# A change to a kernel

A Trainium2 kernel in raw Bass. Each change is traced through the code before it is run; then its result is given, and at the end why.

## The inputs

From the reference program:

~~~python
D_MODEL = 1024
BATCH = 1
SEQ = 512
DEPTH = 1
GRID_W = 64
CTX_LEN = 256
SSD_EXPAND = 2
D_INNER = SSD_EXPAND * D_MODEL
SSD_HEADDIM = 64
SSD_HEADS = D_INNER // SSD_HEADDIM
SSD_GROUPS = 4
SSD_STATE = 128
SSD_CONV = 5
SSD_CHUNK = 128
D_BC = SSD_GROUPS * SSD_STATE
D_XBC = D_INNER + 2 * D_BC
POOL_WINDOWS = (2, 4, 8, 16)
POOL_WIDTH = D_MODEL
POOL_GROUPS = len(POOL_WINDOWS)
POOL_GROUP_DIM = POOL_WIDTH // POOL_GROUPS
IN_SPLITS = (D_INNER, D_INNER + D_XBC, D_INNER + D_XBC + 2 * SSD_HEADS,
             D_INNER + D_XBC + 2 * SSD_HEADS + POOL_WIDTH)
IN_COLS = IN_SPLITS[-1] + 2 * D_MODEL
MOE_GROUPS = 4
MOE_EXPERTS_PER_GROUP = 8
MOE_EXPERTS = MOE_GROUPS * MOE_EXPERTS_PER_GROUP
MOE_TOP_K = 2
D_EXPERT = 512
MOE_BLOCK = 256
DEEPNORM_ALPHA = (2.0 * DEPTH) ** 0.25
DEEPNORM_BETA = (8.0 * DEPTH) ** -0.25
NORM_EPS = 1e-5
HEAD_DIM = 64
ATTN_HEADS = 8
ATTN_WIDTH = ATTN_HEADS * HEAD_DIM
ROPE_DIM = HEAD_DIM // 4
ROPE_THETA = 500000.0
HG_HEADS = 4
def setup_inputs(seed=0):
    out = dict(first_inputs(seed))
    for name, value in second_inputs(seed + 1).items():
        if name != "x":
            out[name + "_2"] = value
    return out
def setup_inputs(seed=0):
    import zlib
    import numpy as np
    out = dict(_drawn_inputs(seed))
    spreads = {}
    factors = {'ctx': 3.192,
     'conv_b': 4.468,
     'd_skip': 3.529,
     'b_router_group': 4.961,
     'b_router_expert': 6.749,
     'ffn1_norm_2': 5.463,
     'mix_norm_2': 3.493,
     'q_norm_2': 8.0,
     'k_norm_2': 8.0,
     'hg_out_norm_2': 7.486,
     'ffn2_norm_2': 7.761}
    for name, (base, spread) in spreads.items():
        noise = np.random.default_rng([zlib.crc32(name.encode()), seed]).standard_normal(out[name].shape)
        drawn = base * np.exp(spread * noise) if base else spread * noise
        out[name] = __import__('jax').numpy.asarray(drawn.astype(out[name].dtype))
    for name, factor in factors.items():
        out[name] = (out[name] * factor).astype(out[name].dtype)
    return out
~~~

## The kernel

This version passes the check below. Parts that the changes do not touch are left out, as marked.

~~~python
from contextlib import ExitStack
import numpy as np
import concourse.bass as bass
from concourse import mybir
F32 = mybir.dt.float32
FR = mybir.dt.float32r
I32 = mybir.dt.int32
U32 = mybir.dt.uint32
ALU = mybir.AluOpType
ACT = mybir.ActivationFunctionType
AX = mybir.AxisListType
ALPHA = 2.0 ** 0.25
# ... lines 13 to 22 left out
_n = 0
for _name, _w in (("b_ada", 48), ("b_gate", 16), ("conv_w", 120), ("conv_b", 24), ("ssd_g", 16),
                  ("pool_scale", 8), ("ln1_g", 8), ("ln1_b", 8), ("ln2_g", 8), ("ln2_b", 8),
                  ("n1", 8), ("nm", 8), ("n2", 8), ("qn", 1), ("kn", 1), ("lb0", 4), ("lb1", 4),
                  ("hn", 1), ("cc", 16)):
    PC[_name] = _n
    _n += _w
NPC = _n
PR_DTB, PR_ALOG, PR_SKIP, PR_RB = 0, 64, 128, 160
NPR = 196
KM = {}
_n = 0
for _name in ("ident", "ones", "o1024", "o2048", "hb", "o128", "triU", "triL", "sU", "sL", "mF", "mB", "psw",
              "iota"):
    KM[_name] = _n
    _n += 128
KM["iotag"] = _n
_n += 32
KM["tok"] = _n
_n += 8
KM["aid"] = _n
_n += 8
KM["slot"] = _n
# ... lines 46 to 51 stand in the diff
NKM = _n
class Signal:
    def __init__(self, sem, counted, step=1):
        self.sem, self.counted, self.step = sem, counted, step
        self.n, self.at = 0, {}
    def next(self, key=None):
        self.n += self.step
        if key is not None:
            self.at[key] = self.n
        return self.sem, self.step
    def mark(self, key):
        self.at[key] = self.n
    def when(self, key):
        return self.sem, self.counted.get(key, 1)
# ... lines 66 to 70 left out
    def wait_ge(self, sem, value):
        if value > self.passed.get(sem.name, 0):
            self.e.wait_ge(sem, value)
            self.passed[sem.name] = value
# ... lines 75 to 78 left out
        self.of = {}
# ... lines 80 to 83 left out
        self.of[key] = i
        return self.banks[i]
    def give(self, key, signal, done):
        self.free.append((self.of[key], signal, done))
    def __getitem__(self, key):
        return self.banks[self.counted.get(key, 0)]
def resolve(I, key):
# ... lines 91 to 99 stand in the diff
        return w[:, 4 * key[2]:4 * key[2] + 4, c * 256:(c + 1) * 256]
    if name == "pm":
        return w[c][:, 2 * key[2]:2 * key[2] + 2, :]
    if name in ("pw", "wdt", "wr"):
        return w[:, c:c + 4, :] if name == "pw" else w[:, :, :]
    k0 = key[2] if len(key) > 2 else 0
    k1 = min(k0 + 1024, w.shape[2])
# ... lines 107 to 112 left out
        self.slot, self.before, self.half, self.half_before = [], [], [], []
# ... lines 114 to 116 left out
        self.split, self.at, self.limit = 0, 0, len(self.keys)
        for e, (what, key, _kind) in enumerate(events):
# ... lines 119 to 159 left out
        self.pe_out, self.dve_out, self.act_out = pe_out, dve_out, act_out
# ... lines 161 to 163 left out
        self.n, self.key, self.hi, self.lo = n, key, hi, lo
class Weights:
    def __init__(self, nc, I, source, slots, halves, events, loads, w_hi, w_lo, pe_out):
        self.nc, self.I, self.source, self.slots, self.halves = nc, I, source, slots, halves
# ... lines 168 to 170 left out
    def raw(self, slot, shape):
        w = shape[1] * shape[2]
        return self.slots[slot][:, 0:w].rearrange("p (a b) -> p a b", a=shape[1])
    def take(self, pe, *key, kind="split"):
# ... lines 175 to 177 left out
        slot, half = (self.plan.slot[n], self.plan.half[n]) if self.plan.keys else (0, 0)
        shape = resolve(self.I, key).shape
        w = shape[1] * shape[2]
        if kind == "raw":
            pe.wait_ge(*self.loads[slot].when(n))
            return Tile(n, key, self.raw(slot, shape), None)
        pe.wait_ge(*self.w_lo.when(n))
        return Tile(n, key, *(self.halves[:, half, j, 0:w].rearrange("p (a b) -> p a b", a=shape[1]) for j in range(2)))
# ... lines 186 to 199 left out
    def load(self, sp, end):
        plan = self.plan
        while self.loaded < min(end, len(plan.keys)):
# ... lines 203 to 209 left out
            self.nc.sync.dma_start(self.raw(slot, source.shape), source).then_inc(*self.loads[slot].next(n))
# ... lines 211 to 215 left out
    def views(self, n):
        shape = resolve(self.I, self.plan.keys[n][0]).shape
        w = shape[1] * shape[2]
# ... lines 219 to 226 left out
    def hi(self, act, *key, taken=False):
        while self.hi_made < self.end(key, taken):
# ... lines 229 to 236 left out
            self.nc.scalar.activation(hi, raw, ACT.Copy).then_inc(*self.w_hi.next(n))
# ... lines 238 to 246 left out
def build(nc, I, outT, counted):
# ... lines 248 to 251 left out
    with ctx:
# ... lines 253 to 257 left out
        psum = Banks([ctx.enter_context(nc.psum_tensor(f"bank{i}", [128, 512], F32)) for i in range(8)],
                     counted.get("banks", {}))
        pe, dve, act, pool, sp = (Engine(e) for e in (nc.tensor, nc.vector, nc.scalar, nc.gpsimd, nc.sync))
        pe_out, dve_out, act_out, pool_out = (signal(n) for n in ("pe_out", "dve_out", "act_out", "pool_out"))
# ... lines 262 to 275 left out
        at = [0]
        def place(name, shape, dt=F32, off=None):
            w = 1
            for x in shape[1:]:
                w *= x
            o_ = at[0] if off is None else off
# ... lines 282 to 284 left out
            assert o_ + w <= WORDS, (name, o_ + w)
            return nc.alloc_sbuf_tensor_at(name, shape, dt, offset=base + 4 * o_)
        cur = [0]
        def here(name, shape, dt=F32):
            w = 1
            for x in shape[1:]:
                w *= x
            t_ = place(name, shape, dt, off=cur[0])
            cur[0] += (w + 7) // 8 * 8
            return t_
# ... lines 295 to 304 left out
        km = place("km", [128, NKM])
# ... lines 306 to 310 left out
        sm = place("sm", [128, 80])
# ... lines 312 to 318 left out
        TMP = [place(f"tmp{i}", [128, 512]) for i in range(6)]
# ... lines 320 to 349 left out
        CBT = here("CBT", [128, 512])
        XC = here("XC", [128, 2, 512])
        Bc = here("Bc", [128, 2, 128])
        ST = [here(f"ST{d}", [128, 512]) for d in range(2)]
# ... lines 354 to 359 stand in the diff
        TQ = [TMP[4], TMP[5]]
        ZB = [SQ2, RA]
        phase(W1)
        ACC = here("ACC", [128, 8, 512])
# ... lines 364 to 389 left out
        more = here("more", [128, NMORE, 1024])
# ... lines 391 to 421 left out
        def rc(*shape):
            w = 1
            for x in shape:
# ... lines 425 to 428 left out
            if len(shape) == 2:
                return v.rearrange("p (a b) -> p a b", a=shape[0])
            if len(shape) == 3:
                return v.rearrange("p (a b c) -> p a b c", a=shape[0], b=shape[1])
# ... lines 433 to 436 left out
        X, Y_, Q, R1, BL = rc(4, 2), rc(4, 2), rc(4, 2), rc(4, 2), rc(4, 2)
        PRD = rc(4, 2, 32)
        LE = rc(NOV, 32)
        SBA = rc(8, 128)
# ... lines 441 to 447 stand in the diff
        lw = sm[:, 16:40]
        dc = sm[:, 40:48]
        mm, transpose = nc.tensor.matmul, nc.tensor.transpose
        activation = nc.scalar.activation
        tensor_tensor, tensor_scalar = nc.vector.tensor_tensor, nc.vector.tensor_scalar
        scalar_tensor_tensor = nc.vector.scalar_tensor_tensor
        def K(name, w=128, p=128):
            return km[0:p, KM[name]:KM[name] + w]
        def C(name, i, w=1):
            return pc[:, PC[name] + i:PC[name] + i + w]
        def bc(ap, n):
            return ap.unsqueeze(2).to_broadcast([ap.shape[0], ap.shape[1], n])
# ... lines 460 to 463 left out
        def cols(i, n=1):
            return slice(i * 128, (i + n) * 128)
        ring = Weights(nc, I, lambda k: resolve(I, k),
                       [raw[:, i, :] for i in range(NRAW)] + [early[:, i, :] for i in range(NMORE)]
                       + [more[:, i, :] for i in range(NMORE)], HLB, counted.get("tiles", []),
                       w_load + w_early + w_more, w_hi, w_lo, pe_out)
        def prod(bank, parts, start=True, stop=True, ready=None):
# ... lines 471 to 478 left out
        def feature(bank, w, xh, xl, k0=0, n=8, **kw):
            return prod(bank, [(w.hi[:, k, :], w.lo[:, k, :], xh[:, k0 + k, :], xl[:, k0 + k, :]) for k in range(n)],
                        **kw)
        def pe_modulation(blocks):
            turns = psum.take(pe, ("turned", blocks[0]))
            mrow = TMP[0] if blocks[0] == 0 else FB[0]
            def turned(b):
# ... lines 486 to 502 stand in the diff
                        yield
                if b > blocks[0]:
                    turned(b - 1)
                psum.give(("mrow", b), act_out, ("mrow", b))
# ... lines 507 to 509 left out
        def pe_fill():
# ... lines 511 to 519 left out
            for c in range(4):
                ws = [ring.take(pe, "wu", c, a) for a in range(2)]
                for i in range(4):
                    bank = psum.take(pe, ("wu", c, i))
                    prod(bank[:, 0:256], [(HTh[:, k, cols(i)], HTl[:, k, cols(i)], ws[k // 4].hi[:, k % 4, :],
# ... lines 525 to 532 left out
        def pe_turn(key, srcs, signal, ready=None):
# ... lines 534 to 536 left out
            for j, src in enumerate(srcs):
                ins = transpose(bank[:, cols(j)], src, K("ident"))
            ins.then_inc(*pe_out.next(key))
            psum.give(key, signal, key)
        def pe_gate(g):
            for j in range(4):
# ... lines 543 to 545 left out
                for c in range(4):
                    ins = transpose(bank[:, cols(c)], Y[:, c, cols(j)], K("ident"))
# ... lines 548 to 563 left out
        def pe_scan(gap):
# ... lines 565 to 577 left out
            for i in range(6):
                ins = transpose(bank[:, i * 64:(i + 1) * 64], CA[0][0:64, cols(i)], K("ident", 64, 64))
# ... lines 580 to 587 left out
            for i in range(4):
                mm(v1[:, i, 0:32], K("triU"), aa[:, i, 0:32], start=True, stop=True)
                mm(v1[:, i, 32:64], K("triL"), aa[:, i, 32:64], start=True, stop=True)
                mm(v2[:, i, :], K("ones"), aa[:, i, :], start=True, stop=True)
            v3 = b2[:, 256:384].rearrange("p (t h) -> p t h", t=2)
            mm(v3[:, 0, 0:32], K("sL"), aa[:, 4, 0:32], start=True, stop=False)
            mm(v3[:, 0, 0:32], K("ones"), aa[:, 5, 0:32], start=False, stop=True)
            mm(v3[:, 1, 0:32], K("sL"), aa[:, 5, 0:32], start=True, stop=True)
            mm(v3[:, 0, 32:64], K("sU"), aa[:, 4, 32:64], start=True, stop=True)
            mm(v3[:, 1, 32:64], K("sU"), aa[:, 5, 32:64], start=True, stop=False)
            mm(v3[:, 1, 32:64], K("ones"), aa[:, 4, 32:64], start=False, stop=True).then_inc(*pe_out.next("acs"))
# ... lines 599 to 603 left out
            for i in range(4):
                ins = transpose(bank[0:64, cols(i)], acs[:, i, :], K("ident"))
            ins.then_inc(*pe_out.next("ats"))
            psum.give("ats", dve_out, "ats")
            def place_chunk(kind, xc):
                ca = CA[PLACE[xc]]
                done = act_out.when(("conv", xc))
                if kind != "c":
                    pe_turn(("turn", xc), [ca[:, cols(c)] for c in range(4)], act_out, done)
                    pe_turn(("turnc", xc), [ca[:, 514 + c * 128:642 + c * 128] for c in range(2)], dve_out)
            gating = iter(())
            for g in range(4):
# ... lines 616 to 637 left out
                for c in range(4):
                    ins = mm(bank[:, cols(c)], BT[:, cols(c)], CTt[:, cols(c)], start=True, stop=True)
# ... lines 640 to 653 left out
                for step in range(4):
                    cs_ = (step, 3 - step)
                    for d in range(2):
# ... lines 657 to 661 left out
                        mm(bank[:, :], CTt[:, cols(cs_[d])], ST[d][:, :], start=True, stop=True).then_inc(
# ... lines 663 to 677 left out
                for h in range(8):
# ... lines 679 to 686 left out
                    for c in range(4):
                        for d in range(2):
                            ins = mm(bank[:, c * 64:(c + 1) * 64], E4[h % 2][d][:, cols(c)], XD[h % 2][:, d, c, :],
# ... lines 690 to 695 left out
        def pe_statistics(i):
            bank = psum.take(pe, ("square", i))
            def sums():
                for j in range(4):
                    pe.wait_ge(*dve_out.when(("square", i, j)))
                    mm(bank[:, :], K("o1024"), TMP[2 + j % 2][:, :], start=(j == 0), stop=(j == 3)).then_inc(
# ... lines 702 to 704 left out
        def pe_norm(i):
            bank = psum.take(pe, ("mean", i))
            pe.wait_ge(*dve_out.when(("mean", i)))
            mm(bank[:, :], K("o1024"), SQ[:, :], start=True, stop=True).then_inc(*pe_out.next(("mean", i)))
# ... lines 709 to 713 left out
        def pe_branches(gating):
            pe_out.mark("scan")
            for n in range(2):
# ... lines 717 to 725 left out
                if n == 0:
# ... lines 727 to 730 left out
                    mm(bank[:, :], K("o2048"), SQ[:, :], start=True, stop=True).then_inc(*pe_out.next("yzsum"))
# ... lines 732 to 864 left out
        def pe_combine():
            for k in range(8):
                bank = psum.take(pe, ("yl", k))
                pe.wait_ge(*dve_out.when(("yl", 3)))
                for i in range(4):
                    ins = transpose(bank[:, cols(i)], YL[:, i, cols(k)], K("ident"))
# ... lines 871 to 910 left out
        def pe_qk():
            for n in range(10):
# ... lines 913 to 918 left out
                if 0 <= n - 1 < 8:
# ... lines 920 to 922 left out
                    mm(bank[:, :], K("hb"), TMP[m % 2][:, :], start=True, stop=True).then_inc(*pe_out.next(("qksum", m)))
                    psum.give(("qksum", m), act_out, ("ln", "qk", m))
                    psum.give(("qk", m), dve_out, ("qkn", m))
                if 0 <= n - 2 < 8:
# ... lines 927 to 929 left out
                    mm(bank[:, :], K("psw"), TMP[2 + m % 2][:, :], start=True, stop=True).then_inc(
# ... lines 931 to 933 left out
        def pe_vi():
            for nm in ("w2v", "w2i"):
                for c in range(2):
                    ws = [ring.take(pe, nm, c, a) for a in range(2)]
                    for i in range(4):
                        bank = psum.take(pe, (nm, c, i))
                        prod(bank[:, 0:256], [(HTh[:, k, cols(i)], HTl[:, k, cols(i)], ws[k // 4].hi[:, k % 4, :],
# ... lines 941 to 948 left out
        def pe_recurrence():
            for h in range(4):
# ... lines 951 to 971 left out
                for c in range(4):
                    ins = mm(bank[:, cols(c)], KD[:, cols(c)], QD[:, cols(c)], start=True, stop=True)
                ins.then_inc(*pe_out.next(("att", h)))
                psum.give(("att", h), dve_out, ("att", h))
                pe_turn(("kwt", h), [KW[:, cols(c)] for c in range(4)], act_out, dve_out.when(("kw", h)))
# ... lines 977 to 979 left out
                for c in range(8):
                    pp = slice(64 * (c % 2), 64 * (c % 2) + 64)
                    mm(b4[c % 2][:, cols(c // 2)], KWT[pp, c // 2, :], HV[pp, c // 2, cols(h)], start=True,
# ... lines 983 to 988 left out
                for c in range(4):
                    for j in range(2):
                        cj = 2 * c + j
                        cs = slice(cj * 64, (cj + 1) * 64)
                        pe.wait_ge(*dve_out.when(("carried", h, cj)))
                        mm(bank[:, cs], HV[:, c, cols(h)], ATT[:, cs], start=True, stop=False)
# ... lines 995 to 999 left out
                mm(bank[:, :], K("o128"), REC, start=True, stop=True).then_inc(*pe_out.next(("recsum", h)))
# ... lines 1001 to 1003 left out
        def pe_mix(squares):
# ... lines 1005 to 1008 left out
            turns = [pe_qk(), pe_vi()]
            for i in range(10):
                next(turns[0])
                if i in (2, 5):
                    next(turns[1])
                    next(turns[1])
            for _v in turns[1]:
                pass
            rec = pe_recurrence()
            for n in range(34):
                if n < 32:
                    h, qt = n // 4, n % 4
                    ps = slice(64 * (h % 2), 64 * (h % 2) + 64)
# ... lines 1022 to 1024 left out
                    mm(bank[:, 0:nk], QT[ps, h // 2, cols(qt)], KT[ps, h // 2, 0:nk], start=True, stop=True).then_inc(
                        *pe_out.next(("s", n)))
                    psum.give(("s", n), dve_out, ("s", n))
                if 0 <= n - 1 < 32:
# ... lines 1029 to 1032 left out
                    for k in range(m % 4 + 1):
                        ins = transpose(bank[:, cols(k)], PB[m % 3][:, cols(k)], K("ident"))
                    ins.then_inc(*pe_out.next(("pt", m)))
                    psum.give(("pt", m), act_out, ("pt", m))
                if 0 <= n - 2:
                    m = n - 2
                    h, qt = m // 4, m % 4
                    ps = slice(64 * (h % 2), 64 * (h % 2) + 64)
# ... lines 1041 to 1044 left out
                    for k in range(qt + 1):
                        ins = mm(bo[ps, cols(qt)], VV[:, k, h * 64:(h + 1) * 64], PT[m % 2][:, k, :],
# ... lines 1047 to 1064 left out
        def act_modulation(blocks):
            mrow = TMP[0] if blocks[0] == 0 else FB[0]
            for b in blocks:
# ... lines 1068 to 1070 left out
                if blocks[0]:
                    ring.hi(act, "wada", b, 3)
                act.wait_ge(*pe_out.when(("mrow", b, 3)))
                if b > blocks[0]:
# ... lines 1075 to 1081 stand in the diff
                act.wait_ge(*pe_out.when(key))
                act.wait_ge(*spilled[i].now())
                activation(FB[i][:, 0:w], psum[key][:, 0:w], ACT.Copy).then_inc(*act_out.next(key))
                act.wait_ge(*act_out.now())
# ... lines 1086 to 1101 left out
        def act_gate(g):
            for j in range(4):
# ... lines 1104 to 1110 left out
                activation(ZB[j % 2][:, :], ZB[j % 2][:, :], ACT.Silu).then_inc(*act_out.next(("zs", q)))
                act.wait_ge(*pool_out.when(("sq", q)))
                activation(YZT[j % 2][:, :], YZT[j % 2][:, :], ACT.Copy, scale=C("ssd_g", q)).then_inc(
# ... lines 1114 to 1117 left out
            for d in range(2):
                act.wait_ge(*dve_out.when(("seg", g, h, d)))
                activation(E4[h % 2][d][:, :], E4[h % 2][d][:, :], ACT.Exp).then_inc(*act_out.next(("dec", g, h, d)))
        def act_start():
# ... lines 1122 to 1128 stand in the diff
            for _m in act_modulation(range(4)):
                pass
            for k in range(8):
                act.wait_ge(*dve_out.when(("xm", k)))
                activation(HTh[:, k, :], XT[:, k, :], ACT.Copy).then_inc(*act_out.next(("ht", k)))
            ring.hi(act, "back", 0)
            for k in range(8):
                act.wait_ge(*dve_out.when(("cm", k)))
                activation(HCh[:, k, :], CTX[:, k, :], ACT.Copy).then_inc(*act_out.next(("hc", k)))
            act.wait_ge(*dve_out.when("pad"))
        def act_scan(gap):
# ... lines 1140 to 1142 left out
            activation(CA[0][0:64, 0:512], psum["dt"][0:64, :], ACT.Copy).then_inc(*act_out.next("dt"))
            act.wait_ge(*pe_out.when("dtc"))
            activation(CA[0][0:64, 512:768], psum["dtc"][0:64, 0:256], ACT.Copy).then_inc(*act_out.next("dtc"))
# ... lines 1146 to 1153 left out
            activation(sm[:, 0:64], pr[:, PR_ALOG:PR_ALOG + 64], ACT.Exp).then_inc(*act_out.next("alog"))
# ... lines 1155 to 1164 left out
            activation(ats[:, 0, :], psum["ats"][0:64, :], ACT.Copy).then_inc(*act_out.next("ats"))
            activation(oneh[:, :, 0], K("ident", 64, 64), ACT.Copy).then_inc(*act_out.next("oneh"))
            def place_chunk(g, kind, xc):
# ... lines 1168 to 1175 left out
                dst = XS[:, :, cols(q)] if kind == "x" else Bt[:, :, :]
                activation(dst, psum[("turn", xc)][:, :].rearrange("p (t n) -> p t n", t=4), ACT.Copy).then_inc(
# ... lines 1178 to 1180 left out
            for g in range(4):
                made = None
                for kind, xc in ORDER[g]:
# ... lines 1184 to 1188 left out
                    activation(CB[i][:, 2:514], psum[("conv", xc)][:, :], ACT.Copy).then_inc(*act_out.next(("in", xc)))
                    n = 512
                    if kind != "c":
                        n = 770
                        act.wait_ge(*pe_out.when(("convc", xc)))
                        activation(CB[i][:, 516:772], psum[("convc", xc)][:, 0:256], ACT.Copy).then_inc(
                            *act_out.next(("inc", xc)))
                    act.wait_ge(*dve_out.when(("tap", xc)))
                    activation(CA[i][:, 0:n], CA[i][:, 0:n], ACT.Silu).then_inc(*act_out.next(("conv", xc)))
# ... lines 1198 to 1205 left out
                activation(CBT[:, :], psum[("cb", g)][:, :], ACT.Copy).then_inc(*act_out.next(("cb", g)))
# ... lines 1207 to 1209 left out
                for d in range(2):
                    act.wait_ge(*pe_out.when(("state", g, d)))
                    activation(ST[d][:, :], psum[("state", g, d)][:, :], ACT.Copy).then_inc(
# ... lines 1213 to 1223 left out
        def act_rsqrt(key, out, bank, eps):
            activation(out, bank, ACT.Ln, bias=K(eps, 1)).then_inc(*act_out.next(("ln", *key)))
# ... lines 1226 to 1235 left out
        def act_branches(gating):
# ... lines 1237 to 1241 left out
            def u_hi(g):
                for m in range(2):
# ... lines 1244 to 1247 left out
                    activation(UU[g % 2][0][:, 2 * m:2 * m + 2, :], TMP[i][:, :].rearrange("p (a b) -> p a b", a=2),
                               ACT.Copy).then_inc(*act_out.next(("u", g, m)))
            for n in range(2):
                if n:
                    act.wait_ge(*pe_out.when("yzsum"))
                for k in range(8):
# ... lines 1254 to 1257 left out
                    activation(YH[:, k, :], TMP[i][:, :], ACT.Copy).then_inc(*act_out.next(("yh", n, k)))
                for c in range(8):
                    ring.hi(act, "wa", c, 1024 * n)
                    if n == 0:
                        act.wait_ge(*pe_out.when(("wa", 0, c)))
                        activation(ACC[:, c, :], psum[("wa", 0, c)][:, :], ACT.Copy).then_inc(
# ... lines 1264 to 1274 left out
            for s_ in range(5):
                if s_ < 4:
                    g = s_
                    ring.hi(act, "pm", g, 1, taken=True)
                    for j in range(2):
# ... lines 1280 to 1282 left out
                        activation(DD[g % 2][0][:, j, :], psum[("pm", g, j)][:, :], ACT.Copy).then_inc(
# ... lines 1284 to 1287 left out
                if s_:
# ... lines 1289 to 1291 left out
                    for m in range(2):
# ... lines 1293 to 1296 left out
                        activation(TMP[4 + m][:, :], psum[("pw", g, m)][:, :], ACT.Copy,
                                   scale=C("pool_scale", k)).then_inc(*act_out.next(("pw", g, m)))
                        act.wait_ge(*act_out.now())
                        activation(YPh[:, k, :], TMP[4 + m][:, :], ACT.Copy).then_inc(*act_out.next(("yp", k)))
                    if g % 2:
                        ring.hi(act, "pw", 2 * g - 2)
            for c in range(8):
                for half, name in enumerate(("ga", "gp")):
                    i = FETCH[(name, c)]
                    act.wait_ge(*fetched[i].when((name, c)))
                    activation(TMP[i][:, :], TMP[i][:, :], ACT.Sigmoid, bias=C("b_gate", 8 * half + c)).then_inc(
# ... lines 1308 to 1311 left out
            for k in range(8):
                activation(MGh[:, k, :], ACC[:, k, :], ACT.Copy).then_inc(*act_out.next(("mg", k)))
# ... lines 1314 to 1319 left out
            for k in range(8):
                act.wait_ge(*dve_out.when(("h2f", k)))
                activation(HTh[:, k, :], HF[:, k, :], ACT.Copy).then_inc(*act_out.next(("h2", k)))
            for k in range(8):
                activation(XT[:, k, :], XT[:, k, :], ACT.Identity, scale=C("ln1_g", k), bias=C("ln1_b", k)).then_inc(
                    *act_out.next(("ln1", k)))
        def act_router():
            ring.hi(act, "wr", 0)
            act.wait_ge(*pe_out.when("lg"))
            activation(LGT[:, :], psum["lg"][0:36, :], ACT.Copy).then_inc(*act_out.next("lg"))
            for i in range(4):
                for q in range(2):
                    act.wait_ge(*pe_out.when(("hr", i, q)))
                    activation(HR[:, i, cols(4 * q, 4)].rearrange("p (t n) -> p t n", t=4),
                               psum[("hr", i, q)][:, :].rearrange("p (t n) -> p t n", t=4), ACT.Copy).then_inc(
                        *act_out.next(("hr", i, q)))
                act.wait_ge(*act_out.now())
                nc.scalar.dma_start(H2[cols(i), :], HR[:, i, :]).then_inc(*h2_out.next(i))
# ... lines 1338 to 1342 left out
        def act_experts(ring, psum, S, blocks):
            def turn_in(j):
                i = j % 2
                for q in range(2):
                    act.wait_ge(*S.pe_out.when(("xg", j, q)))
                    if j > 1:
                        act.wait_ge(*S.pe_out.when(("eu", j - 2, 3)))
                    activation(XGh[i][:, 4 * q:4 * q + 4, :],
                               psum[("xg", j, q)][:, :].rearrange("p (k n) -> p k n", k=4), ACT.Copy).then_inc(
                        *S.act_out.next(("xg", j, q)))
            def last(j):
# ... lines 1354 to 1359 left out
                for n in range(2):
                    activation(YO[i][:, cols(4 * n, 4)], psum[("yo", j, n)][:, :], ACT.Copy).then_inc(
                        *S.act_out.next(("yo", j, n)))
            turn_in(0)
            for j, (b, e) in enumerate(blocks):
                i = j % 2
                for name in ("eg", "eu"):
                    for a in range(4):
                        ring.hi(act, name, e, a)
                act.wait_ge(*S.pe_out.when(("eg", j, 3)))
                if j > 1:
                    act.wait_ge(*S.pe_out.when(("gt", j - 2)))
                activation(GT[i][:, :], psum[("eg", j)][:, :], ACT.Silu).then_inc(*S.act_out.next(("silu", j)))
# ... lines 1373 to 1379 left out
                activation(GTh[i][:, :, :], psum[("gt", j)][:, :].rearrange("p (k n) -> p k n", k=4),
                           ACT.Copy).then_inc(*S.act_out.next(("gt", j)))
            last(len(blocks) - 1)
        def act_combine():
# ... lines 1384 to 1387 left out
            for i in range(4):
                act.wait_ge(*y_in[i].when("y"))
                activation(YL[:, i, :], YI[:, i, 0, :], ACT.Copy, scale=wk[:, i, 0:1]).then_inc(
# ... lines 1391 to 1395 left out
            for k in range(8):
                act.wait_ge(*dve_out.when(("n2m", k)))
                activation(XT[:, k, :], XT[:, k, :], ACT.Identity, scale=C("ln2_g", k), bias=C("ln2_b", k)).then_inc(
# ... lines 1399 to 1401 left out
        def act_rms(name):
            act.wait_ge(*pe_out.when(("square", name, 3)))
            act_rsqrt((name,), RA[:, :], psum[("square", name)][:, :], "eps6")
            for k in range(8):
                act.wait_ge(*dve_out.when((name, "x", k)))
                activation(HTh[:, k, :], TMP[4 + k % 2][:, :], ACT.Copy).then_inc(*act_out.next((name, k)))
        def act_ffn(name, w1, w3, w2, after):
            act_rms(name)
            act.wait_ge(*pe_out.when(("squares", name)))
            for half in range(2):
                for f in range(11):
# ... lines 1413 to 1419 left out
                    activation(TMP[f % 2][:, :], psum[(w1, half, f)][:, :], ACT.Silu).then_inc(
# ... lines 1421 to 1424 left out
                    activation(FAh[:, f, :], TMP[f % 2][:, :], ACT.Copy).then_inc(*act_out.next(("fa", name, half, f)))
# ... lines 1426 to 1444 left out
        def act_vi():
            for nm, dst in (("w2v", VV), ("w2i", HV)):
                for c in range(2):
                    ring.hi(act, nm, c, 1, taken=True)
                    for i in range(4):
# ... lines 1450 to 1452 left out
                        activation(dst[:, i, c * 256:(c + 1) * 256], psum[(nm, c, i)][:, 0:256], ACT.Copy).then_inc(
# ... lines 1454 to 1456 left out
        def act_recurrence():
            for h in range(4):
# ... lines 1459 to 1479 left out
                activation(HGB, psum[("g", h)][:, :], ACT.Silu).then_inc(*act_out.next(("hg", h)))
                yield
                act.wait_ge(*pe_out.when(("kwt", h)))
                activation(KWT, psum[("kwt", h)][:, :].rearrange("p (t n) -> p t n", t=4), ACT.Copy).then_inc(
# ... lines 1484 to 1492 left out
        def act_mix():
            act_rms("nm")
            act.wait_ge(*pe_out.when("mix"))
            turns = [act_qk(), act_vi()]
            for i in range(10):
                next(turns[0])
                if i in (2, 5):
                    next(turns[1])
                    next(turns[1])
            for _v in turns[1]:
# ... lines 1503 to 1508 left out
            for n in range(34):
# ... lines 1510 to 1514 left out
                if 0 <= n - 1 < 32:
# ... lines 1516 to 1521 left out
                    activation(PT[m % 2][:, 0:k, :], psum[("pt", m)][:, 0:k * 128].rearrange("p (k n) -> p k n", k=k),
                               ACT.Copy).then_inc(*act_out.next(("pt", m)))
# ... lines 1524 to 1526 left out
            for c in range(8):
                act.wait_ge(*dve_out.when(("o", 7) if c < 4 else ("mxr", 3)))
                activation(MXh[:, c, :], MX[:, c, :], ACT.Copy).then_inc(*act_out.next(("mx", c)))
# ... lines 1530 to 1561 left out
        def dve_gate(g):
            for j in range(4):
                q = 4 * g + j
                yield
                dve.wait_ge(*act_out.when(("zs", q)))
                dve.wait_ge(*pe_out.when(("gate", q)))
                if q > 1:
                    dve.wait_ge(*yz_out[j % 2].when(q - 2))
# ... lines 1570 to 1575 stand in the diff
            dve.wait_ge(*dve_out.now())
            tensor_scalar(mod[:, 8:16, :], mod[:, 8:16, :], 1.0, None, ALU.add).then_inc(*dve_out.next("mod01"))
            dve.wait_ge(*dve_out.now())
            dve.wait_ge(*x_in.when("ctx"))
# ... lines 1580 to 1593 left out
        def dve_decayed(g, h):
            for d in range(2):
# ... lines 1596 to 1603 left out
                for c in range(4):
                    ins = scalar_tensor_tensor(out=E4[h % 2][d][:, cols(c)], in0=psum[("sums", g, h, d)][:, cols(c)],
                                               scalar=acs[:, c, hh:hh + 1], in1=K("mF" if d == 0 else "mB"),
                                               op0=ALU.subtract, op1=ALU.min)
                ins.then_inc(*dve_out.next(("seg", g, h, d)))
        def dve_scan(gap):
# ... lines 1610 to 1642 left out
            tensor_tensor(aa, dec[:, :, :], sm[:, 0:64].unsqueeze(1).to_broadcast([128, 6, 64]), ALU.mult).then_inc(
# ... lines 1644 to 1660 left out
            def place_chunk(g, kind, xc):
# ... lines 1662 to 1666 left out
                dst = XC[:, :, cols(xc - 4 * g)] if kind == "x" else Bc[:, :, :]
# ... lines 1668 to 1678 left out
            for g in range(4):
                made = None
                for kind, xc in ORDER[g]:
# ... lines 1682 to 1695 left out
                    tensor_scalar(CA[i][:, 0:n], CB[i][:, 0:n], C("conv_w", xc * 5), C("conv_b", xc), ALU.mult,
                                  ALU.add).then_inc(*dve_out.next())
                    for j in range(1, 5):
                        own()
                        scalar_tensor_tensor(out=CA[i][:, 0:n], in0=CB[i][:, j:j + n], scalar=C("conv_w", xc * 5 + j),
# ... lines 1701 to 1791 left out
        def dve_branches(gating):
# ... lines 1793 to 1867 left out
            tensor_tensor(hg_, C("ln1_g", 0, 8), mod[:, 32:40, 0], ALU.mult).then_inc(*dve_out.next())
            tensor_tensor(hb_, C("ln1_b", 0, 8), mod[:, 32:40, 0], ALU.mult).then_inc(*dve_out.next())
# ... lines 1870 to 1881 left out
        def dve_router():
# ... lines 1883 to 1981 left out
            tensor_tensor(SBB[:, :, 1, :], SBB[:, :, 0, :], bc(K("aid", 8), NBLK), ALU.mult).then_inc(*dve_out.next())
            own()
            tensor_tensor(SBB[:, :, 0, :], SBB[:, :, 0, :], bc(K("tok", 8), NBLK), ALU.mult).then_inc(
# ... lines 1985 to 1987 left out
            tensor_scalar(em, v, 0.0, K("slot", 1), ALU.is_equal, ALU.mult).then_inc(*dve_out.next())
# ... lines 1989 to 2022 left out
        def dve_experts(ring, psum, S, blocks):
# ... lines 2024 to 2034 left out
            for j, (b, e) in enumerate(blocks):
# ... lines 2036 to 2039 left out
                dve.wait_ge(*S.act_out.when(("silu", j)))
                dve.wait_ge(*S.pe_out.when(("eu", j, 3)))
                tensor_tensor(GT[i][:, :], GT[i][:, :], psum[("eu", j)][:, :], ALU.mult).then_inc(
# ... lines 2043 to 2180 left out
        def dve_mix():
# ... lines 2182 to 2185 left out
            turns = [dve_qk(), dve_vi()]
# ... lines 2187 to 2193 left out
            tensor_tensor(lw[:, 0:4], C("lb0", 0, 4), C("lb1", 0, 4), ALU.max).then_inc(*dve_out.next())
            own()
            tensor_tensor(lw[:, 4:8], C("lb0", 0, 4), lw[:, 0:4], ALU.subtract).then_inc(*dve_out.next())
            tensor_tensor(lw[:, 8:12], C("lb1", 0, 4), lw[:, 0:4], ALU.subtract).then_inc(*dve_out.next("lw"))
# ... lines 2198 to 2311 left out
        def pool_branches(gating):
            def fetch(key, src):
# ... lines 2314 to 2326 left out
                if len(src.shape) == 3:
# ... lines 2328 to 2356 left out
            nc.gpsimd.dma_start(XT[:, :, :], I["xT"]).then_inc(*x_again.next("x"))
# ... lines 2358 to 2365 left out
        def pool_experts(S, blocks):
            def gather(j):
# ... lines 2368 to 2370 left out
                nc.gpsimd.indirect_dma_start(
                    XG[i][:, :], None, H2, bass.IndirectOffsetOnAxis(ap=ix[:, 0, b:b + 1], axis=0),
                    bounds_check=511, oob_is_err=False).then_inc(*S.gathered[i].next(j))
            def scatter(j):
# ... lines 2375 to 2378 left out
                nc.gpsimd.indirect_dma_start(
                    YD, bass.IndirectOffsetOnAxis(ap=ix[:, 1, b:b + 1], axis=0), YO[i][:, :], None,
# ... lines 2381 to 2397 left out
        def pool_mix():
# ... lines 2399 to 2401 left out
            nc.gpsimd.dma_start(CS[:, :, :], I["cs"]).then_inc(*tables_in.next("cs"))
            nc.gpsimd.dma_start(AL[:, :], I["al"]).then_inc(*tables_in.next("al"))
            nc.gpsimd.dma_start(RST[:, :], I["rst"]).then_inc(*tables_in.next("rst"))
# ... lines 2405 to 2419 left out
        nc.sync.dma_start(pc[:, :], I["pc"]).then_inc(*params_in.next("pc"))
# ... lines 2421 to 2463 left out
        with nc.If(nov > 0):
            o_pe, o_dve, o_act, o_hi, o_lo = (signal("o_" + n) for n in ("pe", "dve", "act", "hi", "lo"))
# ... lines 2466 to 2469 left out
                    e.wait_ge(*s.when("experts"))
                e.wait_ge(*scattered.when(31))
            found = {}
            def theirs(key):
# ... lines 2474 to 2481 stand in the diff
            ring2 = Weights(nc, I, theirs, [raw[:, i, :] for i in range(NRAW)], HLB, counted.get("o_tiles", []), o_load,
                            o_hi, o_lo, o_pe)
            psum2 = Banks([psum.banks[i] for i, _s, _d in psum.free], counted.get("o_banks", {}))
            blocks = [(32 + j, j) for j in range(NOV)]
# ... lines 2486 to 2521 left out
        table.update(tiles=ring.events, o_tiles=ring2.events, banks=psum.of, o_banks=psum2.of)
        assert first or table == counted, [n for n in table if table[n] != counted[n]]
        return table
def program(nc, arrays, counted):
    aps = {n: nc.dram_tensor("in_" + n, a.shape, F32, kind="ExternalInput").ap() for n, a in arrays.items()}
    out = nc.dram_tensor("out_x", (128, 8, 512), F32, kind="ExternalOutput").ap()
    return build(nc, aps, out, counted)
def _chunks(w):
    k, n = w.shape
    return np.ascontiguousarray(w.reshape(k // 128, 128, n // 128, 128).transpose(2, 1, 0, 3)).reshape(
        n // 128, 128, k)
# ... lines 2533 to 2538 stand in the diff
    f = np.float32
    i = np.arange(128)
    m, n = i[:, None], i[None, :]
    km = np.zeros((128, NKM), f)
    def put(name, a):
        a = np.asarray(a, f)
        km[:, KM[name]:KM[name] + a.shape[1]] = a
    put("ident", m == n)
    put("ones", np.ones((128, 128)))
    put("o1024", np.full((128, 128), 1 / 1024))
    put("o2048", np.full((128, 128), 1 / 2048))
    put("hb", (m // 64 == n // 64) / 64)
    put("o128", np.full((128, 128), 1 / 128))
    put("triU", m <= n)
    put("triL", m >= n)
    put("sU", m < n)
    put("sL", m > n)
    put("mF", np.where(n >= m, 0, -1e30))
    put("mB", np.where(n <= m, 0, -1e30))
    md = n % 64
    put("psw", ((md < 8) & (m == n + 8)) | ((md >= 8) & (md < 16) & (m == n - 8)))
    put("iota", np.broadcast_to(n, (128, 128)))
    put("iotag", np.broadcast_to(np.arange(32)[None] // 8, (128, 32)))
    t, k = np.arange(8)[None] // 2, np.arange(8)[None] % 2
# ... lines 2563 to 2568 stand in the diff
    pos = np.arange(512)
    inv = (f(500000.0) ** (-np.arange(0, 16, 2, dtype=f) / f(16))).astype(f)
    ang = pos.astype(f)[:, None] * inv[None]
    cs = np.zeros((128, 2, 512), f)
# ... lines 2573 to 2581 left out
    al = np.where(cnt > 0, np.log(np.maximum(cnt, 1)), -1e30).astype(f).reshape(4, 128, 512).transpose(1, 0, 2)
    rst = np.broadcast_to((pos % 64 != 0).astype(f)[None], (128, 512))
    pm = np.zeros((4, 512, 512), f)
    for g, w in enumerate((2, 4, 8, 16)):
        def win(n_):
            a = np.arange(n_)
# ... lines 2588 to 2590 left out
    pm = pm.reshape(4, 4, 128, 512).transpose(0, 2, 1, 3)
    c = np.ascontiguousarray
    al = np.concatenate([al[:, i, 0:128 * (i + 1)] for i in range(4)], axis=1)
    return {"km": km, "cs": cs, "al": c(al), "rst": c(rst), "pm": c(pm)}
def _lay_out(x):
# ... lines 2596 to 2598 left out
    pc = [_cols(a["b_ada"][0]), _cols(a["b_gate"][0]),
          a["conv_w"][0].reshape(5, 24, 128).transpose(2, 1, 0).reshape(128, 120), _cols(a["conv_b"][0]),
# ... lines 2601 to 2604 left out
          np.stack([_cols(a["c"][0]), _cols(a["c_ctx"])], axis=2).reshape(128, 16)]
    pr = np.concatenate([a["dt_bias"].reshape(-1), a["a_log"].reshape(-1), a["d_skip"].reshape(-1),
                         a["b_router_group"].reshape(-1), a["b_router_expert"].reshape(-1)])
    wre = a["w_router_expert"][0].transpose(1, 0, 2).reshape(1024, 32)
    ab = w2
    r = {
        "pc": np.ascontiguousarray(np.concatenate(pc, axis=1)),
        "pr": np.ascontiguousarray(np.broadcast_to(pr[None], (128, NPR))),
        "xT": _rows(np.ascontiguousarray(a["x"][0].T)), "ctxT": _rows(np.ascontiguousarray(a["ctx"][0].T)),
        "wada": _rows(a["w_ada"][0]), "wdt": _rows(w_in[:, 5120:5184]),
        "wz": _chunks(w_in[:, 0:2048]), "wxbc": _chunks(w_in[:, 2048:5120]),
        "wu": _rows(w_in[:, 5184:6208]), "wg": _chunks(w_in[:, 6208:8256]),
# ... lines 2617 to 2623 stand in the diff
        "f21": _chunks(a["ffn2_w1_2"][0]), "f23": _chunks(a["ffn2_w3_2"][0]), "f22": _chunks(a["ffn2_w2_2"][0]),
    }
    r.update(_constants())
    return r
def kernel(**inputs):
# ... lines 2629 to 2636 left out
    return np.ascontiguousarray(y.transpose(2, 1, 0).reshape(1, 512, 1024))
~~~

## The check

Each version is built for the chip and then run in the instruction-level simulator with its race detector on. The run must end, and the outputs must be finite and agree with the reference within bounds. A version can fail by a data race, a semaphore race, a deadlock, NaN or inf, wrong values, a read of memory that it has not written, or a refusal by the build. The simulator fills memory that was never written with NaN and refuses most reads of bytes that still belong to an earlier tile.

## Change 1, to the kernel above

~~~diff
--- before.py
+++ after.py
@@ -46,6 +46,8 @@
 _n += 1
 KM["hgm"] = _n
 _n += 128
+KM["sel"] = _n
+_n += 8
 KM["eps5"] = _n
 KM["eps6"] = _n + 1
 _n += 8
@@ -91,9 +93,9 @@
     name, c = key[0], key[1]
     w = I[name]
     if name in ("eg", "eu"):
-        return w[c].rearrange("(k p) n -> p k n", p=128)[:, 2 * key[2]:2 * key[2] + 2, :]
+        return w[c][:, 2 * key[2]:2 * key[2] + 2, :]
     if name == "ed":
-        return w[c].rearrange("(k p) n -> p k n", p=128)[:, key[2]:key[2] + 1, :]
+        return w[c][:, key[2]:key[2] + 1, :]
     if name == "wada":
         return w[:, 2 * key[2]:2 * key[2] + 2, c * 512:(c + 1) * 512]
     if name in ("wu", "w2v", "w2i"):
@@ -354,6 +356,7 @@
         XCW = here("XCW", [128, 2, 512])
         XD = [here(f"XD{i}", [128, 2, 4, 64]) for i in range(2)]
         FB = [here(f"FB{i}", [128, 512]) for i in range(2)]
+        SC = here("SC", [128, 8, 32])
         assert cur[0] <= W0 + 4096 + 8192
         E4 = [[TMP[0], TMP[1]], [TMP[2], TMP[3]]]
         SE = [TMP[2], TMP[3]]
@@ -441,7 +444,6 @@
         SBB = rc(8, 2, NBLK)
         fl = rc(2, NBLK)
         em = rc(2, NBLK)
-        sc = sm[:, 64:80]
         aa = TMP[5][:, 0:384].rearrange("p (t h) -> p t h", t=6)
         dtr, ab, e_, u_, l_ = (TMP[i][:, 0:384] for i in range(5))
         hg_, hb_ = sm[:, 0:8], sm[:, 8:16]
@@ -486,17 +488,20 @@
                 pe.wait_ge(*act_out.when(("mrow", b)))
                 pe.wait_ge(*consts_in.when("pr"))
                 for c in range(4):
-                    o_ = 2 * (4 * b + c)
-                    ins = mm(turns[:, o_:o_ + 2], mrow[0:2, cols(c)], K("ident", 2, 2), start=True, stop=True)
+                    o_, p = 2 * (4 * b + c), slice(64 * (c // 2), 64 * (c // 2) + 64)
+                    ins = mm(turns[:, o_:o_ + 2], mrow[p, cols(c % 2)], km[p, KM["sel"]:KM["sel"] + 2], start=True,
+                             stop=True)
                 ins.then_inc(*pe_out.next(("turned", b)))
             for b in blocks:
                 bank = psum.take(pe, ("mrow", b))
                 pe.wait_ge(*act_out.when("silu"))
                 for a in range(4):
                     w = ring.take(pe, "wada", b, a, kind="raw")
-                    for k in range(2):
-                        ins = mm(bank[0:2, :], sc[:, 4 * a + 2 * k:4 * a + 2 * k + 2], w.hi[:, k, :],
-                                 start=(a + k == 0), stop=(a + k == 4))
+                    for half in range(2):
+                        for k in range(2):
+                            j = 2 * half + k
+                            ins = mm(bank[32 * j:32 * j + 32, 0:256], SC[:, 2 * a + k, :],
+                                     w.hi[:, k, 256 * half:256 * half + 256], start=(a == 0), stop=(a == 3))
                     ins.then_inc(*pe_out.next(("mrow", b, a)))
                     ring.done(w)
                     if a == 1:
@@ -1075,7 +1080,7 @@
                     act.wait_ge(*pe_out.when(("turned", b - 1)))
                 elif blocks[0]:
                     act.wait_ge(*spilled[0].now())
-                activation(mrow[0:2, :], psum[("mrow", b)][0:2, :], ACT.Copy).then_inc(*act_out.next(("mrow", b)))
+                activation(mrow[:, 0:256], psum[("mrow", b)][:, 0:256], ACT.Copy).then_inc(*act_out.next(("mrow", b)))
                 yield
         def act_fill():
             def spill(i, key, dst, w):
@@ -1122,7 +1127,8 @@
             nc.scalar.dma_start(km[:, :], I["km"]).then_inc(*consts_in.next("km"))
             nc.scalar.dma_start(pr[:, :], I["pr"]).then_inc(*consts_in.next("pr"))
             act.wait_ge(*params_in.when("pc"))
-            activation(sc, C("cc", 0, 16), ACT.Silu).then_inc(*act_out.next("silu"))
+            act.wait_ge(*dve_out.when("sc0"))
+            activation(SC[:, :, 0:2], C("cc", 0, 16).rearrange("p (k s) -> p k s", s=2), ACT.Silu).then_inc(*act_out.next("silu"))
             act.wait_ge(*act_out.now())
             nc.scalar.dma_start(XT[:, :, :], I["xT"]).then_inc(*x_in.next("x"))
             nc.scalar.dma_start(CTX[:, :, :], I["ctxT"]).then_inc(*x_in.next("ctx"))
@@ -1570,6 +1576,7 @@
                 tensor_tensor(YZT[j % 2][:, :], ZB[j % 2][:, :], psum[("gate", q)][:, :], ALU.mult).then_inc(
                     *dve_out.next(("yz", q)))
         def dve_start():
+            nc.vector.memset(SC[:, :, :], 0.0).then_inc(*dve_out.next("sc0"))
             dve.wait_ge(*params_in.when("pc"))
             for _m in dve_modulation(range(4)):
                 pass
@@ -2474,8 +2481,7 @@
                 j = key[1]
                 if j not in found:
                     found[j] = nc.sync.value_load(eidi[0:1, j:j + 1], min_val=0, max_val=31)
-                v = I[key[0]].rearrange("e (k p) n -> e p k n", p=128)[bass.ds(found[j], 1)]
-                v = v.rearrange("e p k n -> p (e k) n")
+                v = I[key[0]][bass.ds(found[j], 1)].rearrange("e p k n -> p (e k) n")
                 if key[0] == "ed":
                     return v[:, key[2]:key[2] + 1, :]
                 return v[:, 2 * key[2]:2 * key[2] + 2, :]
@@ -2533,6 +2539,9 @@
 def _rows(w):
     k, n = w.shape
     return np.ascontiguousarray(w.reshape(k // 128, 128, n).transpose(1, 0, 2))
+def _parts(w):
+    e, k, n = w.shape
+    return np.ascontiguousarray(w.reshape(e, k // 128, 128, n).transpose(0, 2, 1, 3))
 def _cols(v):
     return v.reshape(-1, 128).T
 def _constants():
@@ -2563,6 +2572,7 @@
     put("tok", t * 128 + m + 1)
     put("aid", (t * 128 + m) * 2 + k + 1)
     put("slot", 1025.0 + m)
+    put("sel", m % 32 == np.arange(2)[None])
     put("eps5", np.full((128, 1), 1e-5))
     put("eps6", np.full((128, 1), 1e-6))
     km[:, KM["hgm"]:KM["hgm"] + 128] = np.where((m // 64 == n // 64) & (m <= n), 1, 0).astype(np.uint32).view(f)
@@ -2617,7 +2627,7 @@
         "pw": _rows(a["pool_w"][0].reshape(1024, 256)),
         "wa": _chunks(a["w_branch_a"][0]), "wb": _chunks(a["w_branch_b"][0]), "wo": _chunks(a["w_out"][0]),
         "wr": _rows(np.concatenate([a["w_router_group"][0], wre], axis=1)),
-        "eg": a["w_expert_gate"][0], "eu": a["w_expert_up"][0], "ed": a["w_expert_down"][0],
+        "eg": _parts(a["w_expert_gate"][0]), "eu": _parts(a["w_expert_up"][0]), "ed": _parts(a["w_expert_down"][0]),
         "w2in": _chunks(np.concatenate([ab[:, 0:1024], ab[:, 1536:2560], ab[:, 3072:3584]], axis=1)),
         "w2v": _rows(ab[:, 1024:1536]), "w2i": _rows(ab[:, 2560:3072]), "wo2": _chunks(a["w_out_2"][0]),
         "f11": _chunks(a["ffn1_w1_2"][0]), "f13": _chunks(a["ffn1_w3_2"][0]), "f12": _chunks(a["ffn1_w2_2"][0]),
~~~

### Trace

1. The hunks, in order.
- `KM["sel"]`: 8 new columns of `km`; `eps5`, `eps6` and `NKM` move by 8.
- `resolve`: `eg`, `eu`, `ed` drop the rearrange and slice `w[c]` directly.
- New SBUF tensor `SC` [128, 8, 32] placed by `here` after `FB`, before the assert.
- `sc = sm[:, 64:80]` is removed.
- `turned`: stationary operand `mrow[p, cols(c % 2)]` on 64 partitions, moving operand `km[p, sel:sel+2]`, output `turns[:, o_:o_+2]`.
- The `mrow` matmuls: four outputs `bank[32j:32j+32, 0:256]`, `start=(a == 0)`, `stop=(a == 3)`.
- `act_modulation`: copies `[:, 0:256]` in place of `[0:2, :]`.
- `act_start`: waits on `dve_out` key `"sc0"`, Silu writes `SC[:, :, 0:2]`.
- `dve_start`: memset of `SC`, increments `dve_out` under `"sc0"`.
- `theirs`: one rearrange after `bass.ds`.
- Host: `_parts`, `put("sel", ...)`, expert weights laid out by `_parts`.

2. Expert layout. `_parts` turns [32, 1024, 512] into [32, 128, 8, 512], so `w[c][:, 2a:2a+2, :]` is [128, 2, 512]. Row `k*128+p` lands at `[p, k]`, the same element the old `"(k p) n -> p k n"` gave. `ed` [32, 512, 1024] becomes [32, 128, 4, 1024], slice [128, 1, 1024]. In `theirs`, [1, 128, k, n] with e of size 1 merges to [128, k, n]. Both paths address the old elements, with a contiguous last dimension on the DRAM side.

3. Constants. `m % 32 == np.arange(2)[None]` is [128, 2]: column s is 1 on partitions s, 32+s, 64+s, 96+s. All `km` offsets come from `KM`, so host and kernel shift together. `km` grows by 32 bytes a partition.

4. The `mrow` matmuls by hand, block b. The tile `wada` is [128, 2, 512], contraction chunks 2a and 2a+1.
- a=0: j=0 writes partitions 0-31 from `SC[:, 0, :]` and weight columns 0:256; j=1 writes 32-63 from `SC[:, 1, :]`, columns 0:256; j=2 writes 64-95 from `SC[:, 0, :]`, columns 256:512; j=3 writes 96-127 from `SC[:, 1, :]`, columns 256:512. All carry start.
- a=1, 2: chunks 2,3 then 4,5 accumulate on the same four quadrants.
- a=3: chunks 6,7, with stop.
Do four starts in one bank clear each other? The Trainium skill, PSUM — Partial Sum Buffer, states that `first_mm` clears the bits of the bank only on the 32-partition quadrants written, and that groups in different quadrants are independent. Each group owns one quadrant, at starts 0, 32, 64, 96, and all four contract over 128 partitions, so they are column tiles of one row tile. No group disturbs another. The old `stop=(a + k == 4)` marked a=3, k=1; the new stop marks a=3 for each group.

5. The turn. Quadrant j holds in row s (0 or 1) the partial sum over even or odd chunks, and rows 2-31 hold zero times weight. c=0: p=0:64, `mrow[0:64, 0:128]`, sums rows s and 32+s, weight columns 0:128. c=1: p=0:64, columns 128:256. c=2: p=64:128, `cols(0)`, weight columns 256:384. c=3: weight columns 384:512. The sums and the order match the old `cols(c)`. Both operands start at the same partition, 0 or 64. The copy reads [128, 256] of the bank, all written in step 4. Values agree, provided `SC` is intact.

6. Are the turn's writes safe in one bank? c=0,1 use row tile 0 and c=2,3 use row tile 64, back to back, with one `then_inc` after the loop and no wait between c=1 and c=2. All four write `turns[:, o_:o_+2]`, all 128 partitions of the single bank from `psum.take(pe, ("turned", blocks[0]))`. The same PSUM page states that different row tiles cannot access one bank at once, that software must synchronise them, and that this was measured to give a collision error at four or more columns and silently wrong sums at one or two. The passing code shows care for this: `mm(b4[c % 2][:, cols(c // 2)], KWT[pp, ...` gives each 64-row tile its own bank, while `bo[ps, cols(qt)]` splits only by output partition. The old turn used `mrow[0:2]` throughout, one row tile. Queue order on TensorE does not keep the two tiles apart, so this is an unordered bank conflict on the first `turned(0)`.

7. First write of `SC`. The memset is the first instruction of `dve_start`; ScalarE waits `dve_out.when("sc0")` before the Silu, and TensorE waits `act_out.when("silu")` before reading, so the memset reaches TensorE's read through the chain. The memset waits on nothing, so no cycle forms. The extra increment shifts `dve_out` counts, which `counted` resolves by key. `C("cc", 0, 16)` as [128, 8, 2] matches the old pairing `sc[:, 2*(2a+k) : +2]`. Columns 2:32 stay zero.

8. Space. `SC` adds 256 words, 1024 bytes, under `assert cur[0] <= W0 + 4096 + 8192`. The start of this phase and several of its tensors are left out, so the total cannot be formed.

9. Lifetime of `SC`. `sc` lived in `sm`, a permanent `place`. `SC` lives in a phase area that `phase(W1)` and later phases overlay. `mrow = TMP[0] if blocks[0] == 0 else FB[0]` shows a second modulation with later blocks, which reads `SC` again and uses `FB[0]`, its neighbour in the same phase, after `spilled[0]`. That places the second read within the phase's life. Which other tensors overlap those 1024 bytes at the start or during the fill is left out; an overlap would give a stale read or a race, but the printed lines do not show one.

10. Operand legality. `SC[:, 2a+k, :]` is a [128, 32] fp32 stationary operand in SBUF; outputs are 256 fp32 columns, within a bank. The Trainium skill, TensorE: Matmul & The Clock Gate, allows output start partitions 0/32/64/96 as column tiles. The Silu's strided SBUF output and the VectorE memset are legal. No block with waits was removed.

11. Weighing. Layout, flags, values and the `SC` semaphore chain close. Space and overlap rest on unseen lines and are only possible. The finding that stands on printed lines is step 6: matmuls from row tiles 0 and 64 write one bank with nothing between them, on every schedule, in the first modulation block. The forecast is a PSUM bank conflict, reported as a race, at c=2 of `turned(0)`.

Verdict before the run: it fails with a data race (chance of passing: 36 in 100).

### Result

The version failed with a data race.

~~~text
PsumBankConflict: PSUM bank conflict (core 0): PE WRITE(bank0) and the earlier PE WRITE(bank0) both use PSUM bank 0, partitions 0-31, and nothing orders them: the earlier instruction is PE instruction #34 and engine PE is only synchronized with PE instructions through #16. PSUM collision: two Tensor Engine matmuls from different row tiles (stationary operands at SBUF partitions 0 and 64, tiling mode 64x128) write the same PSUM bank quadrant (partitions 0-127 and 0-127) without ordering. The PE array runs different row tiles of one tiling mode concurrently; on trn2 this is NRT error 1004 (PSUM_COLLISION) at 4 or more fp32 columns per matmul and silently wrong sums at 1-2 columns.
Prior Instruction I-271 :  PE Matmult out=[dt.float32@bank0_set+2:[[512, 128], [1, 2]]] in=[dt.float32@km_51_set+1969:[[1985, 64], [1, 2]], dt.float32@tmp0_65_set+128:[[512, 64], [1, 128]]] start_tensor_calc=True stop_tensor_calc=True tile_size=(64, 128) tile_position=(0, 0) 
Current Instruction I-272 :  PE Matmult out=[dt.float32@bank0_set+4:[[512, 128], [1, 2]]] in=[dt.float32@km_51_set+129009:[[1985, 64], [1, 2]], dt.float32@tmp0_65_set+32768:[[512, 64], [1, 128]]] start_tensor_calc=True stop_tensor_calc=True tile_size=(64, 128) tile_position=(64, 0) 
~~~

## Trying a fix

Step 6 found it: the message's I-271 is c=1 (bank0+2, tile position (0, 0)), I-272 is c=2 (bank0+4, position (64, 0)). A repair must keep one row tile: contract all 128 partitions, with `sel` zeroing the unwanted half. No other printed place shows the slip.

~~~diff
--- before.py
+++ after.py
@@ -489,7 +489,6 @@
                 pe.wait_ge(*consts_in.when("pr"))
                 for c in range(4):
-                    o_, p = 2 * (4 * b + c), slice(64 * (c // 2), 64 * (c // 2) + 64)
-                    ins = mm(turns[:, o_:o_ + 2], mrow[p, cols(c % 2)], km[p, KM["sel"]:KM["sel"] + 2], start=True,
-                             stop=True)
+                    o_, s_ = 2 * (4 * b + c), KM["sel"] + 2 * (c // 2)
+                    ins = mm(turns[:, o_:o_ + 2], mrow[:, cols(c % 2)], km[:, s_:s_ + 2], start=True, stop=True)
                 ins.then_inc(*pe_out.next(("turned", b)))
             for b in blocks:
@@ -2573,5 +2572,5 @@
     put("aid", (t * 128 + m) * 2 + k + 1)
     put("slot", 1025.0 + m)
-    put("sel", m % 32 == np.arange(2)[None])
+    put("sel", (m % 32 == np.arange(4)[None] % 2) & (m // 64 == np.arange(4)[None] // 2))
     put("eps5", np.full((128, 1), 1e-5))
     put("eps6", np.full((128, 1), 1e-6))
~~~

All four turns now use 128 rows, so queue order suffices in the bank. Columns 0:2 of `sel` pick partitions s and 32+s, columns 2:4 pick 64+s and 96+s; the copy fills all 128 partitions, so the zeroed half is finite. `sel` has eight columns reserved, and no count moves. The remaining risk is the lifetime of `SC` up to the second modulation, which rests on lines left out and was not reached by the failed run. Chance of passing: 80 in 100.

The patched version passed the check.

The run confirms that the patched version ends, agrees with the reference and shows no conflict; it was not run on a chip. The patch cures the fault and gives up only the half-height turns. "A repair must keep one row tile" is too strong: separate banks or a semaphore wait would also separate the two tiles. The forecast's risk over `SC` did not arise. The two edits, to the turn and to `sel`, were tested together.

## Why change 1 failed

The deciding rule comes from the message and from the Trainium skill, PSUM — Partial Sum Buffer: different row tiles of one tiling mode run concurrently and may not write one bank quadrant unsynchronised. Before the change, `mrow[0:2, cols(c)]` always started at partition 0, so every turn used one row tile. The failing version would go wrong on a chip as well: at two columns per matmul both sources give silently wrong sums (not run on a chip).

The trace in hindsight. Step 6 decided it and named the pair that the message reports. Steps 3 and 4, on the constants and the accumulation flags, hold on recounting. Steps 8 and 9 rested on left-out lines. The patched version keeps `SC` and the four quadrant groups unchanged, so its pass settles in the simulator that the space assert holds, that no use of `SC` conflicts with another tensor, and that the flags of step 4 give right values. The trace named no second fault, and none showed.

To carry over. When a change puts matmuls with no wait between them on different row tiles (here 0 and 64, from the start partitions of their operands in SBUF), check whether their outputs share a PSUM bank quadrant. If they do, and the row tiles are of one tiling mode, they need separate banks or quadrants, a semaphore wait or an explicit drain between them, or one row tile for all of them (here the full-height one); TensorE queue order does not separate them.
